# A change to a kernel

A Trainium2 kernel in raw Bass. Each change is traced through the code before it is run; then its result is given, and at the end why.

## The inputs

From the reference program:

~~~python
D_MODEL = 1024
BATCH = 1
SEQ = 256
DEPTH = 1
CHUNK = 64
CONV_CH = D_MODEL // 2
CONV_WIDTH = 31
RET_HEADS = 8
RET_DV = (D_MODEL // 2) // RET_HEADS
RET_DK = RET_DV // 2
D_MIX = CONV_CH + RET_HEADS * RET_DV
N_MEM = 256
XATTN_HEADS = 4
XATTN_HEAD_DIM = D_MODEL // XATTN_HEADS
D_FF = 4 * D_MODEL
ROPE_BASE = 10000.0
EPS = 1e-6
IN_SPLITS = (CONV_CH, CONV_CH, RET_HEADS * RET_DK, RET_HEADS * RET_DK, RET_HEADS * RET_DV, RET_HEADS * RET_DV)
D_IN = sum(IN_SPLITS)
BRANCH_WIDTH = D_MODEL // 2
N_BRANCHES = 3
SB_HEADS = 8
SB_HEAD_DIM = BRANCH_WIDTH // SB_HEADS
SB_BLOCK = 128
SGU_LEN = 128
SGU_GROUPS = 4
SGU_GROUP_DIM = BRANCH_WIDTH // SGU_GROUPS
CONV_WIDTH_2 = 3
MEM_TOKENS = 256
XA_HEADS = 4
XA_HEAD_DIM = D_MODEL // XA_HEADS
FFN_HIDDEN = ((8 * D_MODEL // 3 + 255) // 256) * 256
W_QKV = 3 * BRANCH_WIDTH
W_SGU = 2 * BRANCH_WIDTH
W_CONV = 3 * BRANCH_WIDTH
W_GATES = N_BRANCHES * D_MODEL
IN_COLS = W_QKV + W_SGU + W_CONV + W_GATES
def setup_inputs(seed=0):
    out = dict(first_inputs(seed))
    for name, value in second_inputs(seed + 1).items():
        if name != "x":
            out[name + "_2"] = value
    return out
def setup_inputs(seed=0):
    import zlib
    import numpy as np
    out = dict(_drawn_inputs(seed))
    spreads = {}
    factors = {'conv_ln_w': 4.416,
     'conv_ln_b': 5.527,
     'ret_gn_w': 5.472,
     'norm_xattn_w': 8.0,
     'norm_mem_w': 8.0,
     'norm_mix_g_2': 2.737,
     'sgu_ln_g_2': 8.0,
     'sgu_ln_b_2': 8.0,
     'b_spatial_2': 8.0,
     'norm_xa_g_2': 8.0,
     'mem_norm_g_2': 8.0,
     'norm_ffn_g_2': 14.987,
     'final_g_2': 8.046,
     'norm_mlp_w': 3.385}
    for name, (base, spread) in spreads.items():
        noise = np.random.default_rng([zlib.crc32(name.encode()), seed]).standard_normal(out[name].shape)
        drawn = base * np.exp(spread * noise) if base else spread * noise
        out[name] = __import__('jax').numpy.asarray(drawn.astype(out[name].dtype))
    for name, factor in factors.items():
        out[name] = (out[name] * factor).astype(out[name].dtype)
    return out
~~~

## The kernel

This version passes the check below. Parts that the changes do not touch are left out, as marked.

~~~python
from contextlib import ExitStack
import numpy as np
import concourse.bass as bass
from concourse import mybir
F32 = mybir.dt.float32
F32R = mybir.dt.float32r
I32 = mybir.dt.int32
ACT = mybir.ActivationFunctionType
ALU = mybir.AluOpType
AX_X = mybir.AxisListType.X
P = 128
D = 1024
S = 256
TB = S // P
KD = D // P
HALF = D // 2
# ... lines 17 to 22 left out
RET_HEADS, RET_DK, RET_DV, CHUNK = 8, 32, 64, 64
# ... lines 24 to 45 left out
I_CONV, I_QK, I_RV, I_RG = 0, 4, 6, 8
# ... lines 47 to 57 left out
N_SLABS = I_FF2 + 3 * G2
# ... lines 59 to 71 left out
    before = [i - RING if i >= RING else None for i in range(N_SLABS)]
    return place, uses, before
PLACE, USES, BEFORE = slab_places()
ROW_OF = {"conv_b": 0, "conv_ln_w": 4, "conv_ln_b": 8, "ret_gn_w": 12, "conv_w_2": 16}
ROWS_A = 16 + 4 * CONV3
COLS_G = len(GAIN_COLS) * KD
COLS = COLS_G + ROWS_A + 4 * CONV_W
# ... lines 79 to 102 left out
def build(nc, a, out):
    with ExitStack() as ctx:
        arena = ctx.enter_context(nc.sbuf_tensor("arena", [P, ARENA_WORDS], F32))
        cursor = [0]
        def at(name, shape, off, dt=F32):
            assert off + int(np.prod(shape[1:])) <= ARENA_WORDS, (name, off)
            return nc.alloc_sbuf_tensor_at(name, shape, dt, offset=ARENA + 4 * off)
        def new(name, shape, dt=F32):
            t = at(name, shape, cursor[0], dt)
            cursor[0] += -(-int(np.prod(shape[1:])) // 8) * 8
            return t
# ... lines 114 to 116 left out
        xx = new("xx", [P, KD, 2, S], F32R)
        xh, xl = xx[:, :, 0, :], xx[:, :, 1, :]
        kv0 = cursor[0]
# ... lines 120 to 136 left out
        cols_g, cols_a, cols_b = cols[:, 0:COLS_G], cols[:, COLS_G:COLS_G + ROWS_A], cols[:, COLS_G + ROWS_A:COLS]
        ident = new("ident", [P, P])
        ones = new("ones", [P, P])
        later = new("later", [P, P])
        earlier = new("earlier", [P, P])
        stat = new("stat", [P, 256])
        ln_g = new("ln_g", [P, HALF])
        ln_b = new("ln_b", [P, HALF])
        b_sp = new("b_sp", [P, SGU_GROUPS, P])
        ws_t = new("ws_t", [P, SGU_GROUPS, P])
        t0 = cursor[0]
        k_at, v_at = [(kv0 + 2 * D, kv0), (kv2, kv2 + 2 * D)], [(split0, split0 + 2 * D), (kv2 + 4 * D, kv2 + 6 * D)]
        k_split = [[at(f"k{b + 1}_{part}", [P, KD, NMEM], off, F32R) for part, off in zip("hl", k_at[b])] for b in range(2)]
        v_split = [[at(f"v{b + 1}_{part}", [P, 2, D], off, F32R) for part, off in zip("hl", v_at[b])] for b in range(2)]
# ... lines 151 to 157 stand in the diff
        mem_tok = at("mem_tok", [P, 2, D], mt0)
        m1 = cursor[0]
        sig1 = [at(f"sig1_{j}", [P, 2, S], m1 + 2 * S * j) for j in range(2)]
        rope_t = at("rope_t", [P, 4, TB, 256], kv0)
        dec = at("dec", [P, RET_HEADS, RET_COLS], xn0)
        s_dec = at("s_dec", [P, 2, RET_COLS], m1 + 2 * S)
        cursor[0] = m1 + 2 * S + 2 * RET_COLS
        dist_i = at("dist_i", [P, S], cursor[0], I32)
# ... lines 166 to 169 left out
        pos_i = new("pos_i", [P, TB], I32)
        pos_f = new("pos_f", [P, TB])
        freq = new("freq", [P, ROPE_HALF])
        qk = at("qk", [P, TB, HALF], kv0 + 2 * D)
# ... lines 174 to 180 stand in the diff
        q_h, q_l = new("q_h", [P, KD, S], F32R), new("q_l", [P, KD, S], F32R)
        prob = new("prob", [P, 2 * TB, NMEM])
        probT_h, probT_l = new("probT_h", [P, 2, 2, S], F32R), new("probT_l", [P, 2, 2, S], F32R)
        cursor[0] = t0
# ... lines 185 to 187 left out
        hg_sq = at("hg_sq", [P, TB, D], t0)
        ff_h = at("ff_h", [P, 4, S], split0, F32R)
        ff_l = at("ff_l", [P, 4, S], split0 + D, F32R)
# ... lines 191 to 218 left out
        r_mix, r_mem, r_mem2, r_xa, r_mlp, r_f, r_mix2, r_ff2 = (stats(2) for _ in range(8))
        xmax, xneg, xsum, xinv = stats(8), stats(8), stats(8), stats(8)
        r_mean, r_var, r_y, r_t = stats(16), stats(16), stats(16), stats(16)
        bn6, bn2 = stats(6 * TB), stats(2 * TB)
        ps = ctx.enter_context(nc.psum_tensor("ps", [P, 8, 512], F32))
        def tok(b):
            return ps[:, b, :]
        def feat(b):
            return ps[:, 4 + b, :]
        def blocks(x):
            return x.rearrange("p (t n) -> p t n", n=S)
        def sem(name):
            return ctx.enter_context(nc.semaphore(name))
        w_loaded = [sem(f"w_loaded{s}") for s in range(RING)]
        hi_done, lo_done, slab_used = sem("hi_done"), sem("lo_done"), sem("slab_used")
# ... lines 234 to 237 left out
        mix_hi, mix_lo, cols_loaded, ws_loaded = (sem(x) for x in ("mix_hi", "mix_lo", "cols_loaded", "ws_loaded"))
        x_loaded = [sem("x_loaded0"), sem("x_loaded1")]
        mem_loaded, mem_scales = sem("mem_loaded"), sem("mem_scales")
        pos_loaded, sgu_loaded = sem("pos_loaded"), sem("sgu_loaded")
# ... lines 242 to 248 stand in the diff
        norm_sq, norm_xn, norm_t, norm_hi, norm_lo = (sem(f"norm_{x}") for x in ("sq", "xn", "t", "hi", "lo"))
        pool_step = sem("pool_step")
        ang_ready, sincos_ready = sem("ang_ready"), sem("sincos_ready")
        sig_ready, u_ready, rg_ready, rv_ready, qk_ready = (sem(x) for x in ("sig_ready", "u_ready", "rg_ready", "rv_ready", "qk_ready"))
# ... lines 253 to 259 stand in the diff
        conv_out, conv_hi, conv_lo = sem("conv_out"), sem("conv_hi"), sem("conv_lo")
        k_ready, v_ready = sem("k_ready"), sem("v_ready")
        k1_hi, k1_lo, v1_lo, k2_lo, v2_lo = (sem(x) for x in ("k1_hi", "k1_lo", "v1_lo", "k2_lo", "v2_lo"))
        xq_hi, xp_hi = sem("xq_hi"), sem("xp_hi")
# ... lines 264 to 283 left out
        def _(sp):
            def load(i, src, step=0, wait_step=0):
                s = PLACE[i]
                if BEFORE[i] is not None:
                    sp.wait_ge(slab_used, BEFORE[i] + 1 + wait_step)
                dst = w_ring[:, s, :].rearrange("p (k n) -> p k n", n=src.shape[2])
                sp.dma_start(dst, src).then_inc(w_loaded[s], 16)
            def panel_a(w, col, n=256):
                return w.rearrange("(k p) n -> p k n", p=P)[:, :, col:col + n]
            def rows_b_form(w, row, col=0, n=D, nk=2):
                return w[row:row + nk * P, col:col + n].rearrange("(k p) n -> p k n", p=P)
            w_in = a["w_in"]
            ring0, ring1 = (w_ring[:, s, :].rearrange("p (k n) -> p k n", n=256) for s in range(2))
            x_t = a["x_t"].rearrange("(k p) t -> p k t", p=P)
            lead, rest = slice(0, P), slice(P, 2 * P)
            for m in range(4):
                k = slice(2 * m, 2 * m + 2)
                sp.dma_start(x_raw[:, k, :], x_t[:, k, :]).then_inc(chunk_loaded[m], 16)
                sp.dma_start(ring0[:, k, lead], panel_a(w_in, 0, P)[:, k, :]).then_inc(chunk_loaded[m], 16)
            for m in range(2):
                k = slice(4 * m, 4 * m + 4)
                sp.dma_start(ring0[:, k, rest], panel_a(w_in, P, P)[:, k, :]).then_inc(w_loaded[0], 16)
            sp.dma_start(ring1[:, :, lead], panel_a(w_in, HALF, P)).then_inc(second_loaded, 16)
            sp.dma_start(ring1[:, :, rest], panel_a(w_in, HALF + P, P)).then_inc(w_loaded[1], 16)
            load(I_CONV + 2, panel_a(w_in, 256))
            load(I_CONV + 3, panel_a(w_in, HALF + 256))
            for tb in range(TB):
                sp.dma_start(h[:, tb, :], a["x"][0, tb * P:(tb + 1) * P, :]).then_inc(x_loaded[tb], 16)
            for j in range(2):
                load(I_QK + j, rows_b_form(w_in, 512 * j, 2 * HALF, HALF, 4))
            sp.dma_start(mem_tok[:, :, :], a["mem"].rearrange("a (t p) d -> p (a t) d", p=P)).then_inc(mem_loaded, 16)
# ... lines 315 to 321 stand in the diff
                load(I_V1[j], rows_b_form(a["xkv_w"], 256 * j, D))
            sp.dma_start(ws_t[:, :, :], a["w_spatial_t"].rearrange("g s t -> s g t")).then_inc(ws_loaded, 16)
            for j in range(4):
                load(I_K1 + j, panel_a(a["xkv_w"], 256 * j))
            for j in range(4):
                load(I_K2 + j, panel_a(a["w_k_xa_2"].squeeze(0), 256 * j))
            for j in range(4):
                load(I_V2 + j, rows_b_form(a["w_v_xa_2"].squeeze(0), 256 * j))
            for j, k in enumerate(OUT1_ORDER):
                load(I_OUT1 + j, rows_b_form(a["w_out"], 256 * k))
# ... lines 332 to 337 left out
            with sp.Fori(0, G1) as g:
                for c in range(2):
                    load(I_FF1 + c, up[:, :, bass.ds(g * 512 + 256 * c, 256)], wait_step=4 * g)
                for c in range(2):
                    load(I_FF1 + 2 + c, down[:, bass.ds(g * 4 + 2 * c, 2), :], wait_step=4 * g)
# ... lines 343 to 375 left out
            with sp.Fori(0, 2) as t:
                for c in range(2, 6):
                    i = ff2_gate(c)
                    load(i, wg[:, :, bass.ds(t * 1024 + 256 * c, 256)], wait_step=12 * t)
                    load(i + 1, wu[:, :, bass.ds(t * 1024 + 256 * c, 256)], wait_step=12 * t)
                    load(i + 2, wd[:, bass.ds(t * 8 + 2 * c - 2, 2), :], wait_step=12 * t)
# ... lines 382 to 390 left out
        def _(pool):
# ... lines 392 to 398 left out
            pool.memset(ident[:, :], 0.0).then_inc(fill, 1)
# ... lines 400 to 415 left out
            def after(ins):
                count[0] += 1
                ins.then_inc(pool_step, 1)
                pool.wait_ge(pool_step, count[0])
            def memory_scales(use, r):
# ... lines 421 to 423 left out
                for n in range(3):
# ... lines 425 to 427 left out
                    ins = pool.tensor_tensor(r, pt[:, :], r, ALU.mult)
                    if n < 2:
                        after(ins)
                ins.then_inc(mem_scales, 1)
# ... lines 432 to 455 left out
            pool.wait_ge(s_dec_ready, RET_HEADS)
# ... lines 457 to 469 left out
        def _(pe):
# ... lines 471 to 478 left out
            def form_a(i, banks, xt, n=256, step=0, ready=None, low_ready=None):
                if i > 1:
                    pe.wait_ge(lo_done, weight_count(i) + step)
                wh, wl = slab(i, n)
                nk = SLAB // n
                for b in range(n // P):
                    for k in range(nk):
                        if i == 0 and b == 0 and k % 2 == 0:
                            pe.wait_ge(part_lo, k // 2 + 1)
                        if i == 0 and b == 1 and k % 4 == 0:
                            pe.wait_ge(*((lo_done, 1) if k else (part_lo, 5)))
                        if i == 1 and k == 0:
                            pe.wait_ge(*((lo_done, 2) if b else (part_lo, 6)))
                        if ready and b == 0:
                            ready(k)
                        c = slice(b * P, (b + 1) * P)
                        o = feat(banks[b // 2])[:, (b % 2) * S:(b % 2 + 1) * S]
                        if low_ready and b == 0:
                            pe.matmul(o, wh[:, k, c], xt[0][:, k, :], start=k == 0, stop=False)
                            pe.matmul(o, wl[:, k, c], xt[0][:, k, :], start=False, stop=False)
                            low_ready(k)
                            mm = pe.matmul(o, wh[:, k, c], xt[1][:, k, :], start=False, stop=k == nk - 1)
                        else:
                            mm = mm3(o, (wh[:, k, c], wl[:, k, c]), (xt[0][:, k, :], xt[1][:, k, :]), k == 0, k == nk - 1)
                mm.then_inc(slab_used, 1)
# ... lines 504 to 517 stand in the diff
                wh, wl = slab(i, n)
                nk = SLAB // n
                for kk in kks or range(nk):
                    for tb in tbs:
                        t = slice(tb * P, (tb + 1) * P)
                        for half in range(n // HALF):
                            c = slice(half * HALF, (half + 1) * HALF)
                            mm = mm3(tok(2 * tb + half) if n == D else None, (xt[0][:, k0 + kk, t], xt[1][:, k0 + kk, t]),
                                     (wh[:, kk, c], wl[:, kk, c]), first and kk == 0, last and kk == nk - 1)
                return mm
            def form_b_last(i, k0, xt, kks, half, last, step=0, cut=slice(0, HALF)):
                pe.wait_ge(lo_done, weight_count(i) + step)
                wh, wl = slab(i, D)
# ... lines 531 to 535 left out
            def form_b(i0, xt, order, ready, between, second=None):
                for j in range(2):
                    ready(order[j])
                    if second and j == 0:
                        form_b_rows(i0, 2 * order[0], xt, (0,), True, False)
                        second()
                        form_b_rows(i0, 2 * order[0], xt, (1,), True, False).then_inc(slab_used, 1)
                    else:
                        form_b_rows(i0 + j, 2 * order[j], xt, (0, 1), j == 0, False).then_inc(slab_used, 1)
# ... lines 545 to 550 left out
                form_b_rows(i0 + 2, 2 * order[2], xt, (1,), False, False, kks=(1,)).then_inc(slab_used, 1)
                form_b_last(i0 + 3, 2 * order[3], xt, (0, 1), 0, True).then_inc(half_done, 1)
                form_b_last(i0 + 3, 2 * order[3], xt, (0, 1), 1, True).then_inc(slab_used, 1)
            def form_b_half(i0, bank, xt, between=None):
                for j in range(2):
                    pe.wait_ge(lo_done, weight_count(i0 + j))
                    wh, wl = slab(i0 + j, HALF)
                    for kk in range(4):
                        k = 4 * j + kk
                        for tb in range(TB):
                            t = slice(tb * P, (tb + 1) * P)
                            mm = mm3(tok(bank + tb), (xt[0][:, k, t], xt[1][:, k, t]), (wh[:, kk, :], wl[:, kk, :]),
                                     k == 0, k == KD - 1)
                    mm.then_inc(slab_used, 1)
                    if between and j == 0:
                        between()
            def memory_transpose(n, src, ms):
                pe.wait_ge(norm_xn, 2 * n + 2)
                for m in ms:
# ... lines 570 to 575 left out
                    mm.then_inc(slab_used if n == N_MEM2 and m == 3 else norm_t, 1)
            def normed(n):
                pe.wait_ge(norm_lo, KD * (n + 1))
            def raw_transpose(n, tb, upd=None):
                first = {bank: k1 for bank, k0, k1 in raw_pieces(n, 0)}
                for m, (bank, k0, k1) in enumerate(raw_pieces(n, tb)):
                    if upd is not None:
                        pe.wait_ge(h_updated, 6 * upd + 2 * tb + m + 1)
                    if tb == 1 and bank in first:
                        pe.wait_ge(raw_lo, 16 * (n - R_XA) + first[bank])
# ... lines 586 to 598 left out
            def x_attention(b, i_q, i_o, ready, between):
# ... lines 600 to 651 left out
                form_b(i_o, (xh, xl), range(4), head, between, second)
            x_t, m_t = (xh, xl), (mem_h, mem_l)
            form_a(0, (0,), x_t, ready=lambda k: pe.wait_ge(mix_hi, k + 1), low_ready=lambda k: pe.wait_ge(mix_lo, k + 1))
            form_a(1, (1,), x_t)
            form_a(2, (2,), x_t)
            form_a(3, (3,), x_t)
            spread(ROW_MIX, tok(2))
            form_b_half(I_QK, 0, x_t)
            pe.wait_ge(row_ready, 1)
            def first_memory():
                pe.wait_ge(u_ready, 2)
# ... lines 663 to 685 stand in the diff
                if hd >= 4:
                    pe.wait_ge(s_dec_ready, hd - 3)
                else:
                    pe.wait_ge(v1_lo, hd + 1)
                r = slice(RET_DK * (hd % 4), RET_DK * (hd % 4 + 1))
                f = hd // 4
                pe.matmul(tok(hd % 4)[:, 0:S], qkT[r, 2 + f, 0:P], qkT[r, f, 0:S], start=True, stop=True)
                pe.matmul(tok(hd % 4)[:, S:S + P], qkT[r, 2 + f, P:S], qkT[r, f, P:S],
# ... lines 694 to 704 left out
            def keys(i, bank, xt):
                if i in (I_K1, I_K1 + 1):
                    pe.wait_ge(norm_lo, KD * (N_MEM2 + 1) - (6, 4)[i - I_K1])
# ... lines 708 to 725 left out
            def ret_transpose():
                pe.wait_ge(ry_ready, 1)
                for f in range(4):
                    for tb in range(TB):
                        mm = pe.transpose(feat(2 + f // 2)[:, (f % 2) * S + tb * P:(f % 2) * S + (tb + 1) * P],
                                          ry[:, tb, f * P:(f + 1) * P], ident[:, :])
                mm.then_inc(ry_t, 1)
            keys(I_K2 + 3, 1, m2_t)
            ret_transpose()
            pe.wait_ge(s_dec_ready, RET_HEADS)
            for j in range(4):
# ... lines 737 to 743 stand in the diff
                    mm = pe.matmul(feat(3 - 2 * tb)[:, 0:P], ones[:, :], c_acc[:, c, tb * P:(tb + 1) * P], start=c == 0, stop=c == 3)
                mm.then_inc(conv_mean, 1)
            pe.wait_ge(ret_lo, 1)
            pe.wait_ge(v2_lo, 2)
            form_b_rows(I_OUT1, 2 * OUT1_ORDER[0], x_t, (0,), True, False)
# ... lines 749 to 754 left out
            form_b_rows(I_OUT1, 2 * OUT1_ORDER[0], x_t, (1,), True, False).then_inc(slab_used, 1)
            spread(ROW_CONV, feat(2))
            form_b_rows(I_OUT1 + 1, 2 * OUT1_ORDER[1], x_t, (0, 1), False, False).then_inc(slab_used, 1)
# ... lines 758 to 764 left out
            form_b_rows(I_OUT1 + 2, 2 * OUT1_ORDER[2], x_t, (1,), False, False, kks=(1,)).then_inc(slab_used, 1)
            form_b_last(I_OUT1 + 3, 2 * OUT1_ORDER[3], x_t, (0, 1), 0, True).then_inc(half_done, 1)
            form_b_last(I_OUT1 + 3, 2 * OUT1_ORDER[3], x_t, (0, 1), 1, True).then_inc(slab_used, 1)
# ... lines 768 to 770 left out
            def mlp1(g, first=False, last=False):
# ... lines 772 to 784 left out
                if last:
# ... lines 786 to 791 left out
                    form_b_rows(i + 2, 0, u_t, (1,), False, False, step=step, kks=(1,)).then_inc(slab_used, 1)
                    form_b_last(i + 3, 2, u_t, (0, 1), 0, True, step=step).then_inc(half_done, 1)
                    form_b_last(i + 3, 2, u_t, (0, 1), 1, True, step=step).then_inc(slab_used, 1)
                else:
                    for c in range(2):
                        pe.wait_ge(ff_lo, two + c + 1)
                        form_b_rows(i + 2 + c, 2 * c, u_t, (0, 1), first and c == 0, False, step=step).then_inc(slab_used, 1)
# ... lines 799 to 859 left out
            pe.wait_ge(ug_in, 2)
# ... lines 861 to 877 left out
            for n, br in enumerate(BRANCH_ORDER):
                for half in range(2):
# ... lines 880 to 883 left out
                    for j in range(2):
                        if r > 0:
                            pe.wait_ge(gate_in, 2 * r - 1 + j)
# ... lines 887 to 896 left out
            form_b(I_OUT2, x_t, range(4), lambda s: pe.wait_ge(merged_lo, 1 + s // 2),
# ... lines 898 to 911 left out
            def glu_out(i, done, first=False, step=0):
                pe.wait_ge(glu_lo, done)
                form_b_rows(i, 0, (ff_h, ff_l), (0, 1), first, False, step=step).then_inc(slab_used, 1)
# ... lines 915 to 931 left out
            form_b_last(N_SLABS - 2, 0, (ff_h, ff_l), (0, 1), 1, False).then_inc(slab_used, 1)
            form_b_last(N_SLABS - 1, 2, (ff_h, ff_l), (0, 1), 1, True, cut=slice(0, S)).then_inc(quarter_done, 1)
            wh, wl = slab(N_SLABS - 1, D)
            for kk in range(2):
                mm = mm3(feat(3)[:, 0:S], (ff_h[:, 2 + kk, P:S], ff_l[:, 2 + kk, P:S]), (wh[:, kk, D - S:D], wl[:, kk, D - S:D]), kk == 0, kk == 1)
            mm.then_inc(slab_used, 1)
        @block.scalar
        def _(act):
            count = [0]
            def after(ins):
                count[0] += 1
                ins.then_inc(act_step, 1)
                act.wait_ge(act_step, count[0])
            def hi(i, turn=0):
                s = PLACE[i]
                act.wait_ge(w_loaded[s], 16 * (USES[i] + 1 + (s == 0)) + 16 * turn)
                act.activation(w_hi[:, s, :], w_ring[:, s, :], ACT.Copy).then_inc(hi_done, 1)
# ... lines 949 to 953 left out
            def memory_rows(n, src, r):
                act.wait_ge(mem_scales, n + 1)
                for tb in range(TB):
                    act.activation(src[:, tb, :], src[:, tb, :], ACT.Copy, scale=r[:, tb:tb + 1]).then_inc(norm_xn, 1)
            def memory_split_hi(n, dst, ks=range(KD)):
                for k in ks:
                    if k % 2 == 0:
                        act.wait_ge(*((slab_used, I_M2 + 1) if n == N_MEM2 and k == 6 else (norm_t, 4 * n + k // 2 + 1)))
                    c = KD * (C_MEM + n) + k
                    act.activation(dst[:, k, :], feat(memory_bank(n, k // 2))[:, (k % 2) * S:(k % 2 + 1) * S], ACT.Copy, scale=cols_g[:, c:c + 1]).then_inc(norm_hi, 1)
            def raw_split_hi(n, tb, which=range(4)):
                for m, (bank, k0, k1) in enumerate(raw_pieces(n, tb)):
# ... lines 966 to 968 left out
                    for k in range(k0, k1):
                        act.activation(xh[:, k, tb * P:(tb + 1) * P], ps[:, bank, (k - k0) * P:(k - k0 + 1) * P], ACT.Copy,
                                       scale=cols_g[:, KD * n + k:KD * n + k + 1]).then_inc(raw_hi, 1)
            def row_copy(m, bank):
                act.wait_ge(row_t, m + 1)
                act.activation(r_row[:, 0, :], bank[:, 0:S], ACT.Copy).then_inc(row_ready, 1)
            def used_slab(i):
                act.wait_ge(slab_used, i + 1)
# ... lines 977 to 992 left out
            for m in range(4):
                act.wait_ge(chunk_loaded[m], 32)
                q = slice(2 * m, 2 * m + 2)
                act.activation(high[0][:, q, lead], ring[0][:, q, lead], ACT.Copy).then_inc(part_hi, 1)
                for k in (2 * m, 2 * m + 1):
                    act.activation(xh[:, k, :], x_raw[:, k, :], ACT.Copy, scale=cols_g[:, KD * R_MIX + k:KD * R_MIX + k + 1]).then_inc(mix_hi, 1)
            act.wait_ge(w_loaded[0], 32)
            for m in range(2):
                q = slice(4 * m, 4 * m + 4)
                act.activation(high[0][:, q, rest], ring[0][:, q, rest], ACT.Copy).then_inc(hi_done if m else part_hi, 1)
            act.wait_ge(second_loaded, 16)
            act.activation(high[1][:, :, lead], ring[1][:, :, lead], ACT.Copy).then_inc(part_hi, 1)
            act.wait_ge(w_loaded[1], 16)
            act.activation(high[1][:, :, rest], ring[1][:, :, rest], ACT.Copy).then_inc(hi_done, 1)
# ... lines 1007 to 1014 left out
            def gate_sigmoid(j):
                act.wait_ge(sig_in, j + 1)
# ... lines 1017 to 1020 left out
            act.wait_ge(mix_lo, KD)
# ... lines 1022 to 1030 left out
            for tb in range(TB):
                act.activation(qk[:, tb, :], tok(tb), ACT.Copy, scale=r_mix[:, tb:tb + 1]).then_inc(qk_ready, 1)
# ... lines 1033 to 1035 left out
            memory_split_hi(N_MEM, mem_h, range(4, KD))
            used_slab(I_RV + 1)
            for tb in range(TB):
                act.activation(rv[:, tb, :], tok(2 + tb), ACT.Copy, scale=r_mix[:, tb:tb + 1]).then_inc(rv_ready, 1)
            hi(10)
            act.wait_ge(dist_set, 1)
            act.wait_ge(norm_sq, 2 * Q_MEM + 2)
            for hd in range(RET_HEADS):
                act.activation(dec[:, hd, :], dist[:, :], ACT.Exp, scale=float(LOG_G[hd])).then_inc(dec_ready, 1)
            for b in range(2):
# ... lines 1046 to 1057 stand in the diff
                norm_square(mem2_tok, tb, Q_MEM2, mem2_sq[:, tb, :])
            hi(14)
            memory_rows(N_MEM2, mem2_tok, r_mem2)
            act.wait_ge(norm_sq, 2 * Q_MEM2 + 2)
            memory_split_hi(N_MEM2, mem2_h, range(4))
            hi(15)
            memory_split_hi(N_MEM2, mem2_h, range(4, KD))
            hi(16)
            def keys(i, j, bank):
                used_slab(i + j)
                k = kT if i == I_K1 else k_split[1][0]
                act.activation(k[:, 2 * j:2 * j + 2, :], blocks(feat(bank)), ACT.Copy).then_inc(k_ready, 1)
            def values(b, last):
                used_slab(last)
                for m in range(2):
                    for half in range(2):
                        act.activation(v_split[b][0][:, m, half * HALF:(half + 1) * HALF], tok(2 * m + half), ACT.Copy).then_inc(v_ready, 1)
# ... lines 1075 to 1080 left out
            hi(22)
            act.wait_ge(ry_centred, 1)
            act.activation(ry_sq[:, :, :], ry[:, :, :], ACT.Square).then_inc(ry_squared, 1)
            keys(I_K2, 1, 1)
            hi(23)
# ... lines 1086 to 1094 stand in the diff
            act.activation(k_split[0][0][:, :, :], kT[:, :, :], ACT.Copy).then_inc(k1_hi, 1)
            hi(27)
            hi(28)
            values(1, I_V2 + 3)
            def conv_square(tb):
# ... lines 1100 to 1106 left out
            for tb in range(TB):
                t = slice(tb * P, (tb + 1) * P)
                act.wait_ge(conv_normed, tb + 1)
                for c in range(4):
                    ins = act.activation(c_out[:, c, t], c_acc[:, c, t], ACT.Silu, bias=cols_a[:, ROW_OF["conv_ln_b"] + c:ROW_OF["conv_ln_b"] + c + 1],
                                         scale=cols_a[:, ROW_OF["conv_ln_w"] + c:ROW_OF["conv_ln_w"] + c + 1])
                    ins.then_inc(conv_out, 1)
                act.wait_ge(conv_out, 4 * tb + 4)
                act.activation(xh[:, 0:4, t], c_out[:, :, t], ACT.Copy).then_inc(conv_hi, 1)
            boundary(R_XA, Q_XA, I_Q1)
            def x_attention(b, i_q, i_o):
                def q(j):
                    used_slab(i_q + j)
                    act.activation(q_h[:, 2 * j:2 * j + 2, :], blocks(feat(j)), ACT.Copy).then_inc(xq_hi, 1)
# ... lines 1121 to 1125 left out
                def p_t(hd):
# ... lines 1127 to 1129 left out
                    act.activation(probT_h[:, hd % 2, :, :], blocks(feat(hd)), ACT.Copy).then_inc(xp_hi, 1)
                def out_hi(hd):
                    act.wait_ge(xo_ready, 4 * b + hd + 1)
                    act.activation(xh[:, 2 * hd:2 * hd + 2, :], blocks(feat(hd)), ACT.Copy).then_inc(xo_hi, 1)
# ... lines 1134 to 1155 left out
            def mlp1(g, first=False, splits=True):
                step = 0 if first else 4 * g
                two = 0 if first else 2 * g
                for c in range(2):
                    act.wait_ge(slab_used, I_FF1 + c + 1 + step)
                    if not splits and c == 1:
# ... lines 1162 to 1164 left out
                        act.activation(ff_h[:, 2:4, :], blocks(ff_r[:, 1, :]), ACT.Square).then_inc(ff_hi, 1)
                    else:
                        if not first:
                            act.wait_ge(relu_sq, two - 1 + c)
                        act.activation(blocks(ff_s[:, c, :]), ps[:, 4 + 2 * c:6 + 2 * c, S:2 * S], ACT.Copy).then_inc(up_part, 1)
                        act.wait_ge(relu_sq, two + c + 1)
                        act.activation(ff_h[:, 2 * c:2 * c + 2, :], blocks(ff_u[:, c, :]), ACT.Copy).then_inc(ff_hi, 1)
# ... lines 1172 to 1209 left out
            def sb_split(p):
                act.wait_ge(sb_out, p + 1)
                act.activation(y_h[0][:, p, :], tok(2)[:, 0:S], ACT.Copy).then_inc(sb_hi, 1)
# ... lines 1213 to 1232 left out
            for tb in range(TB):
                act.activation(v2[:, tb, :], tok(tb), ACT.Copy, scale=r_mix2[:, tb:tb + 1]).then_inc(sbv_ready, 1)
            hi(I_ZV)
            for j in range(2):
                act.wait_ge(ug_in, j + 1)
# ... lines 1238 to 1241 left out
            for tb in range(TB):
                act.activation(vg[:, tb, :], tok(2 + tb), ACT.Gelu, scale=r_mix2[:, tb:tb + 1]).then_inc(vg_ready, 1)
# ... lines 1244 to 1250 left out
            act.activation(y_h[1][:, :, :], ug[:, :, :], ACT.Copy).then_inc(yb_hi, 1)
# ... lines 1252 to 1337 left out
        def _(dve):
            count = [0]
            def after(ins):
                count[0] += 1
                ins.then_inc(dve_step, 1)
                dve.wait_ge(dve_step, count[0])
# ... lines 1344 to 1353 left out
            def memory_split_lo(n, hi_t, lo_t, ks=range(KD)):
                for k in ks:
                    dve.wait_ge(norm_hi, KD * n + k - k % 2 + 2)
                    c = KD * (C_MEM + n) + k
                    dve.scalar_tensor_tensor(lo_t[:, k, :], feat(memory_bank(n, k // 2))[:, (k % 2) * S:(k % 2 + 1) * S], cols_g[:, c:c + 1],
                                             hi_t[:, k, :].bitcast(F32), ALU.mult, ALU.subtract).then_inc(norm_lo, 1)
            def raw_split_lo(n, tb, which=range(4)):
                t = slice(tb * P, (tb + 1) * P)
                for m, (bank, k0, k1) in enumerate(raw_pieces(n, tb)):
# ... lines 1363 to 1365 left out
                    for k in range(k0, k1):
                        dve.scalar_tensor_tensor(xl[:, k, t], ps[:, bank, (k - k0) * P:(k - k0 + 1) * P], cols_g[:, KD * n + k:KD * n + k + 1],
                                                 xh[:, k, t].bitcast(F32), ALU.mult, ALU.subtract).then_inc(raw_lo, 1)
# ... lines 1369 to 1372 left out
            def scales_on_diagonal(r):
                for tb in range(TB):
                    dve.tensor_scalar(diag[:, tb, :], ident[:, :], r[:, tb:tb + 1], None, ALU.mult).then_inc(diag_ready, 1)
            def row_of_scales(n):
                return r_row[:, n, :].unsqueeze(1).broadcast_to([P, 2, S])
            def update(upd, last_slab, scale=None):
                def add(tb, part, parts):
# ... lines 1380 to 1383 left out
                    else:
                        dve.wait_ge(slab_used, last_slab + 1)
# ... lines 1386 to 1388 left out
                    if scale is None:
                        ins = dve.tensor_tensor(h[:, tb, c], new, h[:, tb, c], ALU.add)
                    else:
                        ins = dve.scalar_tensor_tensor(h[:, tb, c], new, scale[:, tb:tb + 1], h[:, tb, c], ALU.mult, ALU.add)
                    ins.then_inc(h_updated, 1)
# ... lines 1394 to 1398 left out
            def boundary(n, upd, last_slab, use, r, nxt):
# ... lines 1400 to 1408 left out
                if n == R_XA:
                    dve.wait_ge(k1_hi, 1)
                    dve.tensor_tensor(k_split[0][1][:, :, :], kT[:, :, :], k_split[0][0][:, :, :].bitcast(F32), ALU.subtract).then_inc(k1_lo, 1)
# ... lines 1412 to 1416 left out
            for m in range(4):
                q = slice(2 * m, 2 * m + 2)
                dve.wait_ge(part_hi, m + 1)
                dve.tensor_tensor(low[0][:, q, lead], ring[0][:, q, lead], high[0][:, q, lead].bitcast(F32), ALU.subtract).then_inc(part_lo, 1)
                for k in (2 * m, 2 * m + 1):
                    dve.wait_ge(mix_hi, k + 1)
                    dve.scalar_tensor_tensor(xl[:, k, :], x_raw[:, k, :], cols_g[:, KD * R_MIX + k:KD * R_MIX + k + 1],
                                             xh[:, k, :].bitcast(F32), ALU.mult, ALU.subtract).then_inc(mix_lo, 1)
            for m in range(2):
                q = slice(4 * m, 4 * m + 4)
                dve.wait_ge(*((hi_done, 1) if m else (part_hi, 5)))
                dve.tensor_tensor(low[0][:, q, rest], ring[0][:, q, rest], high[0][:, q, rest].bitcast(F32), ALU.subtract).then_inc(lo_done if m else part_lo, 1)
            for b, n in enumerate((lead, rest)):
                dve.wait_ge(*((hi_done, 2) if b else (part_hi, 6)))
                dve.tensor_tensor(low[1][:, :, n], ring[1][:, :, n], high[1][:, :, n].bitcast(F32), ALU.subtract).then_inc(lo_done if b else part_lo, 1)
# ... lines 1432 to 1438 left out
            def scaled_gate(j):
                dve.wait_ge(slab_used, 2 * j + 2)
                dve.wait_ge(row_ready, 1)
                dve.tensor_tensor(sig1[j][:, :, :], blocks(feat(2 * j + 1)), row_of_scales(0), ALU.mult).then_inc(sig_in, 1)
                dve.wait_ge(tables_ready, 2 + ROPE_HALF)
                dve.tensor_tensor(u_pad[:, 2 * j:2 * j + 2, CONV_W - 1:], blocks(feat(2 * j)), row_of_scales(0), ALU.mult).then_inc(u_scaled, 1)
# ... lines 1445 to 1454 left out
            def conv(n):
                for m in range(done[0], min(done[0] + n, len(order))):
# ... lines 1457 to 1460 left out
                    if k == 0:
                        bias = cols_a[:, ROW_OF["conv_b"] + c:ROW_OF["conv_b"] + c + 1]
                        ins = dve.tensor_scalar(c_acc[:, c, :], win, tap, bias, ALU.mult, ALU.add)
                    else:
                        dve.wait_ge(conv_step, prev + 1)
                        ins = dve.scalar_tensor_tensor(c_acc[:, c, :], win, tap, c_acc[:, c, :], ALU.mult, ALU.add)
                    ins.then_inc(conv_step, 1)
# ... lines 1468 to 1479 left out
            dve.tensor_tensor(both, both, cols_g[:, KD * C_F:KD * (C_F + 1)], ALU.mult).then_inc(gain_product, 1)
            memory_split_lo(N_MEM, mem_h, mem_l, range(4))
            dve.wait_ge(sincos_ready, 1)
            dve.wait_ge(qk_ready, 2)
# ... lines 1484 to 1492 left out
            dve.tensor_tensor(res[:, :, :, 0, :], t[0], t[1], ALU.subtract)
            after(dve.tensor_tensor(res[:, :, :, 1, :], t[2], t[3], ALU.add))
            dve.sem_inc(rope_ready, 2)
            lo(9)
            memory_split_lo(N_MEM, mem_h, mem_l, range(4, KD))
            lo(10)
            conv(12)
            def ret_decay(hd):
                dve.wait_ge(ret_s, hd + 1)
                dve.wait_ge(dec_ready, hd + 1)
                if hd >= 2:
# ... lines 1504 to 1512 stand in the diff
                        dve.wait_ge(v_ready, 4 * b + 2 * m + half + 1)
                        c = slice(half * HALF, (half + 1) * HALF)
                        dve.tensor_tensor(v_split[b][1][:, m, c], tok(2 * m + half), v_split[b][0][:, m, c].bitcast(F32), ALU.subtract).then_inc(done, 1)
            def k_lo(j):
# ... lines 1517 to 1526 stand in the diff
            dve.sem_inc(mem_scales, 1)
            conv(8)
            lo(14)
            conv(5)
# ... lines 1531 to 1533 left out
            memory_split_lo(N_MEM2, mem2_h, mem2_l, range(4, KD))
# ... lines 1535 to 1544 left out
            dve.wait_ge(ret_pv, RET_HEADS)
# ... lines 1546 to 1549 left out
            after(dve.tensor_scalar(r_mean, r_mean, -1.0 / RET_DV, None, ALU.mult))
            for tb in range(TB):
                after(dve.tensor_tensor(ry[:, tb, :].rearrange("p (g e) -> p g e", e=RET_DV), heads[tb],
                                        r_mean[:, H8[tb]].unsqueeze(2).broadcast_to([P, RET_HEADS, RET_DV]), ALU.add))
            dve.sem_inc(ry_centred, 1)
            lo(22)
            conv(2)
            k_lo(1)
            dve.wait_ge(ry_squared, 1)
            all_heads = [x[:, :, :].rearrange("p t (g e) -> p (t g) e", e=RET_DV) for x in (ry, ry_sq)]
# ... lines 1560 to 1579 stand in the diff
            conv(len(order))
            lo(27)
            value_rests(1, v2_lo)
            for tb in range(TB):
                t = slice(tb * P, (tb + 1) * P)
                dve.wait_ge(conv_mean, tb + 1)
                dve.scalar_tensor_tensor(c_acc[:, :, t], feat(3 - 2 * tb)[:, 0:P].unsqueeze(1).broadcast_to([P, 4, P]), -1.0 / HALF,
# ... lines 1587 to 1593 left out
            for tb in range(TB):
                t = slice(tb * P, (tb + 1) * P)
                dve.tensor_tensor(c_acc[:, :, t], c_acc[:, :, t], feat(2)[:, t].unsqueeze(1).broadcast_to([P, 4, P]), ALU.mult).then_inc(conv_normed, 1)
            lo(29)
            for tb in range(TB):
                t = slice(tb * P, (tb + 1) * P)
                dve.wait_ge(conv_hi, tb + 1)
                dve.tensor_tensor(xl[:, 0:4, t], c_out[:, :, t], xh[:, 0:4, t].bitcast(F32), ALU.subtract).then_inc(conv_lo, 1)
# ... lines 1602 to 1604 left out
            def x_attention(b, i_o):
# ... lines 1606 to 1615 left out
                def out_lo(hd):
                    dve.wait_ge(xo_hi, 4 * b + hd + 1)
                    f = slice(2 * hd, 2 * hd + 2)
                    dve.tensor_tensor(xl[:, f, :], blocks(feat(hd)), xh[:, f, :].bitcast(F32), ALU.subtract).then_inc(xo_lo, 1)
                def q_lo(j):
                    dve.wait_ge(xq_hi, 4 * b + j + 1)
                    f = slice(2 * j, 2 * j + 2)
                    dve.tensor_tensor(q_l[:, f, :], blocks(feat(j)), q_h[:, f, :].bitcast(F32), ALU.subtract).then_inc(xq_ready, 1)
                def p_lo(hd):
                    dve.wait_ge(xp_hi, 4 * b + hd + 1)
                    dve.tensor_tensor(probT_l[:, hd % 2, :, :], blocks(feat(hd)), probT_h[:, hd % 2, :, :].bitcast(F32), ALU.subtract).then_inc(xpT_ready, 1)
# ... lines 1627 to 1654 left out
            def mlp1(g, first=False, splits=True):
                step = 0 if first else 4 * g
                two = 0 if first else 2 * g
                for c in range(2):
# ... lines 1659 to 1661 left out
                    else:
                        dve.wait_ge(up_part, two + c + 1)
                        own = ps[:, 4 + 2 * c:6 + 2 * c, 0:S]
                        dve.tensor_tensor(blocks(ff_s[:, c, :]), own, blocks(ff_s[:, c, :]), ALU.add).then_inc(up_sum, 1)
# ... lines 1666 to 1670 left out
                    dve.tensor_tensor(ff_l[:, f, :], blocks(ff_u[:, c, :]), ff_h[:, f, :].bitcast(F32), ALU.subtract).then_inc(ff_lo, 1)
# ... lines 1672 to 1705 left out
            for j in range(4):
                if j == 0:
                    dve.wait_ge(row_ready, 2)
                dve.wait_ge(slab_used, I_SBQK + j + 1)
# ... lines 1710 to 1718 left out
            for j in range(2):
                dve.wait_ge(slab_used, I_ZU + j + 1)
                dve.tensor_tensor(ug[:, 2 * j:2 * j + 2, :], blocks(feat(j)), row_of_scales(0), ALU.mult).then_inc(ug_in, 1)
# ... lines 1722 to 1803 left out
            for k in range(CONV3):
                for c in range(4):
                    tap, win = cols_a[:, tap3 + 4 * k + c:tap3 + 4 * k + c + 1], y3_pad[:, c, k:k + S]
                    if k == 0:
                        ins = dve.tensor_scalar(acc3[:, c, :], win, tap, None, ALU.mult)
                    else:
                        ins = dve.scalar_tensor_tensor(acc3[:, c, :], win, tap, acc3[:, c, :], ALU.mult, ALU.add)
# ... lines 1811 to 1829 left out
            for n in range(BRANCHES):
                for half in range(2):
# ... lines 1832 to 1852 left out
                    if n == 0:
                        for j in range(2):
                            ins = dve.tensor_tensor(m[:, 2 * j:2 * j + 2, :], blocks(feat(2 + j)), sig2[:, 2 * j:2 * j + 2, :], ALU.mult)
# ... lines 1856 to 1974 left out
~~~

## The check

Each version is built for the chip and then run in the instruction-level simulator with its race detector on. The run must end, and the outputs must be finite and agree with the reference within bounds. A version can fail by a data race, a semaphore race, a deadlock, NaN or inf, wrong values, a read of memory that it has not written, or a refusal by the build. The simulator fills memory that was never written with NaN and refuses most reads of bytes that still belong to an earlier tile.

## Change 1, to the kernel above

~~~diff
--- before.py
+++ after.py
@@ -151,7 +151,7 @@
         u_pad = new("u_pad", [P, 4, CONV_W - 1 + S])
         c_acc = new("c_acc", [P, 4, S])
         x_raw = at("x_raw", [P, KD, S], xn0)
-        rgs = new("rgs", [P, 4, S])
+        rgs = new("rgs", [P, TB, HALF])
         mt0 = cursor[0]
         qkT = new("qkT", [P, 4, S])
         rv = new("rv", [P, TB, HALF])
@@ -174,7 +174,6 @@
         ry = at("ry", [P, TB, HALF], kv0 + 2 * D)
         qkr = at("qkr", [P, TB, HALF], kv0 + 3 * D)
         ry_sq = at("ry_sq", [P, TB, HALF], kv0 + 3 * D)
-        retT = at("retT", [P, 4, S], kv0 + 3 * D)
         c_sq = at("c_sq", [P, 4, S], t0)
         c_out = at("c_out", [P, 4, S], t0)
         cursor[0] = t0
@@ -242,7 +241,7 @@
         gain_loaded, gain_used = sem("gain_loaded"), sem("gain_used")
         raw_t, raw_hi, raw_lo, hg_ready, h_scaled = sem("raw_t"), sem("raw_hi"), sem("raw_lo"), sem("hg_ready"), sem("h_scaled")
         diag_ready, row_t, row_ready = sem("diag_ready"), sem("row_t"), sem("row_ready")
-        sig_in, rg_in, ug_in, gate_in, glu_in_ready = (sem(x) for x in ("sig_in", "rg_in", "ug_in", "gate_in", "glu_in_ready"))
+        sig_in, ug_in, gate_in, glu_in_ready = (sem(x) for x in ("sig_in", "ug_in", "gate_in", "glu_in_ready"))
         fill, const_ready, tables_ready, dist_set = sem("fill"), sem("const_ready"), sem("tables_ready"), sem("dist_set")
         ws_masked, pad3_ready = sem("ws_masked"), sem("pad3_ready")
         act_step, dve_step = sem("act_step"), sem("dve_step")
@@ -253,7 +252,7 @@
         rope_ready, qk_t, qkT_ready = sem("rope_ready"), sem("qk_t"), sem("qkT_ready")
         ret_s, dec_ready, s_dec_ready, ret_pv = sem("ret_s"), sem("dec_ready"), sem("s_dec_ready"), sem("ret_pv")
         ry_centred, ry_squared, ry_ready, ry_t = sem("ry_centred"), sem("ry_squared"), sem("ry_ready"), sem("ry_t")
-        ret_ready, ret_hi, ret_lo = sem("ret_ready"), sem("ret_hi"), sem("ret_lo")
+        ret_hi, ret_lo = sem("ret_hi"), sem("ret_lo")
         conv_step = sem("conv_step")
         conv_mean, conv_centred = sem("conv_mean"), sem("conv_centred")
         conv_squared, conv_var, conv_normed = sem("conv_squared"), sem("conv_var"), sem("conv_normed")
@@ -315,7 +314,7 @@
             for j in range(2):
                 load(I_RV + j, rows_b_form(w_in, 512 * j, 3 * HALF, HALF, 4))
             for j in range(2):
-                load(I_RG + j, panel_a(w_in, 4 * HALF + 256 * j))
+                load(I_RG + j, rows_b_form(w_in, 512 * j, 4 * HALF, HALF, 4))
             for j in range(4):
                 if j == 3:
                     load(I_M2, a["mem_2"].rearrange("a (t p) d -> p (a t) d", p=P))
@@ -504,14 +503,15 @@
             def form_a_pair(i, bank, step=0, ready=(), low_ready=None):
                 pe.wait_ge(lo_done, weight_count(i) + step)
                 wh, wl = slab(i, 256)
-                for b in range(2):
-                    o = feat(bank + b)
-                    for k in range(KD):
+                for k in range(KD):
+                    if ready:
+                        ready(k)
+                    for b in range(2):
                         c = slice(b * P, (b + 1) * P)
-                        if ready and b == 0:
-                            ready(k)
-                        mm = pe.matmul(o, wh[:, k, c], xx[:, k, :, :].rearrange("p e t -> p (e t)"), start=k == 0, stop=False)
-                        mm = pe.matmul(o[:, 0:S], wl[:, k, c], xx[:, k, 0, :], start=False, stop=k == KD - 1)
+                        pe.matmul(feat(bank + b), wh[:, k, c], xx[:, k, :, :].rearrange("p e t -> p (e t)"), start=k == 0, stop=False)
+                    for b in range(2):
+                        c = slice(b * P, (b + 1) * P)
+                        mm = pe.matmul(feat(bank + b)[:, 0:S], wl[:, k, c], xx[:, k, 0, :], start=False, stop=k == KD - 1)
                 mm.then_inc(slab_used, 1)
             def form_b_rows(i, k0, xt, tbs, first, last, step=0, n=D, kks=None):
                 pe.wait_ge(lo_done, weight_count(i) + step)
@@ -663,23 +663,23 @@
                 memory_transpose(N_MEM, mem_tok, (0, 1))
             form_b_half(I_RV, 2, x_t, first_memory)
             memory_transpose(N_MEM, mem_tok, (2, 3))
-            form_a(I_RG, (0,), x_t)
-            pe.wait_ge(qk_ready, 2)
-            pe.wait_ge(rope_ready, 2)
-            for f in range(4):
-                for tb in range(TB):
-                    mm = pe.transpose(tok(f // 2)[:, (f % 2) * S + tb * P:(f % 2) * S + (tb + 1) * P],
-                                      qkr[:, tb, f * P:(f + 1) * P], ident[:, :])
-                if f % 2:
-                    mm.then_inc(qk_t, 1)
-            form_a(I_RG + 1, (1,), x_t)
+            def rotated_turn():
+                pe.wait_ge(qk_ready, 2)
+                pe.wait_ge(rope_ready, 2)
+                for f in range(4):
+                    for tb in range(TB):
+                        mm = pe.transpose(tok(f // 2)[:, (f % 2) * S + tb * P:(f % 2) * S + (tb + 1) * P],
+                                          qkr[:, tb, f * P:(f + 1) * P], ident[:, :])
+                    if f % 2:
+                        mm.then_inc(qk_t, 1)
+            form_b_half(I_RG, 4, x_t, rotated_turn)
             pe.wait_ge(qkT_ready, 2)
             pe.wait_ge(rv_ready, 2)
             for j in range(4):
                 pe.wait_ge(norm_lo, 2 * j + 2)
                 form_b_rows(I_V1[j], 2 * j, m_t, (0, 1), j == 0, j == 3).then_inc(slab_used, 1)
                 if j == 2:
-                    pe.wait_ge(rg_in, 2)
+                    pe.wait_ge(rg_ready, 2)
                     normed(N_MEM)
                     memory_transpose(N_MEM2, w_ring[:, PLACE[I_M2], :].rearrange("p (t n) -> p t n", n=D), range(4))
             def ret_scores(hd):
@@ -737,7 +737,7 @@
                 form_b_rows(I_V2 + j, 2 * j, m2_t, (0, 1), j == 0, j == 3).then_inc(slab_used, 1)
             pe.wait_ge(const_ready, 3)
             pe.wait_ge(conv_step, 4 * CONV_W)
-            pe.wait_ge(ret_ready, 1)
+            pe.wait_ge(ret_lo, 1)
             pe.wait_ge(k2_lo, 4)
             for tb in range(TB):
                 for c in range(4):
@@ -1046,12 +1046,10 @@
                 act.wait_ge(qk_t, b + 1)
                 act.activation(qkT[:, 2 * b:2 * b + 2, :], blocks(tok(b)), ACT.Copy).then_inc(qkT_ready, 1)
             hi(11)
-            def gate_silu(j):
-                act.wait_ge(rg_in, j + 1)
-                act.activation(rgs[:, 2 * j:2 * j + 2, :], rgs[:, 2 * j:2 * j + 2, :], ACT.Silu).then_inc(rg_ready, 1)
-            gate_silu(0)
             hi(12)
-            gate_silu(1)
+            used_slab(I_RG + 1)
+            for tb in range(TB):
+                act.activation(rgs[:, tb, :], feat(tb), ACT.Silu, scale=r_mix[:, tb:tb + 1]).then_inc(rg_ready, 1)
             mem2_tok = w_ring[:, PLACE[I_M2], :].rearrange("p (t n) -> p t n", n=D)
             act.wait_ge(w_loaded[PLACE[I_M2]], 16 * (USES[I_M2] + 1 + (PLACE[I_M2] == 0)))
             for tb in range(TB):
@@ -1086,9 +1084,11 @@
             keys(I_K2, 2, 0)
             hi(24)
             keys(I_K2, 3, 1)
+            act.wait_ge(ry_t, 1)
+            for f in range(4):
+                w = cols_a[:, ROW_OF["ret_gn_w"] + f:ROW_OF["ret_gn_w"] + f + 1]
+                act.activation(xh[:, 4 + f, :], feat(2 + f // 2)[:, (f % 2) * S:(f % 2 + 1) * S], ACT.Copy, scale=w).then_inc(ret_hi, 1)
             hi(25)
-            act.wait_ge(ret_ready, 1)
-            act.activation(xh[:, 4:8, :], retT[:, :, :], ACT.Copy).then_inc(ret_hi, 1)
             hi(26)
             act.wait_ge(ret_lo, 1)
             act.wait_ge(k_ready, 4)
@@ -1504,9 +1504,6 @@
                     dve.wait_ge(ret_pv, hd - 1)
                 sc = RET_DK ** -0.5
                 dve.scalar_tensor_tensor(s_dec[:, hd % 2, :], tok(hd % 4)[:, 0:RET_COLS], sc, dec[:, hd, :], ALU.mult, ALU.mult).then_inc(s_dec_ready, 1)
-            def scaled_gate_ret(j):
-                dve.wait_ge(slab_used, I_RG + j + 1)
-                dve.tensor_tensor(rgs[:, 2 * j:2 * j + 2, :], blocks(feat(j)), row_of_scales(0), ALU.mult).then_inc(rg_in, 1)
             def value_rests(b, done):
                 for m in range(2):
                     for half in range(2):
@@ -1517,10 +1514,8 @@
                 dve.wait_ge(k_ready, 4 + j + 1)
                 f = slice(2 * j, 2 * j + 2)
                 dve.tensor_tensor(k_split[1][1][:, f, :], blocks(feat(j % 2)), k_split[1][0][:, f, :].bitcast(F32), ALU.subtract).then_inc(k2_lo, 1)
-            scaled_gate_ret(0)
             lo(11)
             conv(4)
-            scaled_gate_ret(1)
             lo(12)
             conv(2)
             token_scales(Q_MEM2, r_mem2)
@@ -1560,20 +1555,20 @@
             after(dve.tensor_reduce(r_var, all_heads[1], AX_X, ALU.add))
             after(dve.tensor_scalar(r_var, r_var, 1.0 / RET_DV, EPS, ALU.mult, ALU.add))
             rsqrt(r_var, r_y, r_t)
-            dve.tensor_tensor(all_heads[0], all_heads[0], r_y.unsqueeze(2).broadcast_to([P, 2 * RET_HEADS, RET_DV]), ALU.mult).then_inc(ry_ready, 1)
+            after(dve.tensor_tensor(all_heads[0], all_heads[0], r_y.unsqueeze(2).broadcast_to([P, 2 * RET_HEADS, RET_DV]), ALU.mult))
+            dve.wait_ge(rg_ready, 2)
+            dve.tensor_tensor(ry[:, :, :], ry[:, :, :], rgs[:, :, :], ALU.mult).then_inc(ry_ready, 1)
             lo(23)
             k_lo(2)
             lo(24)
             conv(10)
             k_lo(3)
-            dve.wait_ge(ry_t, 1)
-            dve.wait_ge(rg_ready, 2)
             for f in range(4):
+                dve.wait_ge(ret_hi, f + 1)
                 w = cols_a[:, ROW_OF["ret_gn_w"] + f:ROW_OF["ret_gn_w"] + f + 1]
-                ins = dve.scalar_tensor_tensor(retT[:, f, :], feat(2 + f // 2)[:, (f % 2) * S:(f % 2 + 1) * S], w, rgs[:, f, :], ALU.mult, ALU.mult)
-            ins.then_inc(ret_ready, 1)
-            dve.wait_ge(ret_hi, 1)
-            dve.tensor_tensor(xl[:, 4:8, :], retT[:, :, :], xh[:, 4:8, :].bitcast(F32), ALU.subtract).then_inc(ret_lo, 1)
+                ins = dve.scalar_tensor_tensor(xl[:, 4 + f, :], feat(2 + f // 2)[:, (f % 2) * S:(f % 2 + 1) * S], w,
+                                               xh[:, 4 + f, :].bitcast(F32), ALU.mult, ALU.subtract)
+            ins.then_inc(ret_lo, 1)
             lo(25)
             conv(9)
             lo(26)
~~~

### Trace

1. The hunks in order.
 - `rgs` becomes `[P, TB, HALF]`; `retT`, `rg_in` and `ret_ready` go.
 - The `I_RG` slabs load in row form, 4 x 512 words.
 - `form_a_pair` moves k outside b and alternates `feat(bank)` and `feat(bank + 1)`.
 - The gate projection becomes `form_b_half(I_RG, 4, x_t, rotated_turn)`; PE's memory wait changes to `rg_ready` 2, and the wait before the conv means to `ret_lo` 1.
 - ACT applies Silu straight from `feat(tb)`, and writes `xh[:, 4 + f, :]` from `feat(2 + f // 2)` with `ret_hi` +1 per f.
 - DVE loses `scaled_gate_ret`, multiplies `ry` by `rgs`, and writes `xl[:, 4 + f, :]` from PSUM after `ret_hi >= f + 1`.

2. Shapes and columns. `rgs` is 4 x 256 = 1024 words before and 2 x 512 = 1024 after, so later offsets stay put. The gate's columns begin after 512 + 512 + 256 + 256 + 512 = 2048 = `4 * HALF`. Slab j=0 takes rows 0 to 511 and j=1 rows 512 to 1023, matching `k = 4 * j + kk`. A slab is 4 x 512 = 2048 words, the same as 8 x 256. The operands agree.

3. Gate projection. `tok(4 + tb)` is `ps[:, 4 + tb, :]`, which is `feat(tb)`. Start falls at k=0 and stop at k=7, with one group per bank. `rotated_turn` runs after j=0 and writes `tok(0)` and `tok(1)`, banks 0 and 1, so the open groups in banks 4 and 5 keep their bits. `slab_used` still rises by two. Does the earlier write of bank 5 meet an old reader? `first_memory` has waited `u_ready` 2, after the first gates. The body of `memory_bank` is left out, so the location of the memory transposes cannot be fully checked; the printed lines show no conflict.

4. Gate reader. ACT's `used_slab(I_RG + 1)` waits for the last matmul of both banks. For tb=0 it reads bank 4 and for tb=1 bank 5, with `r_mix[:, tb:tb + 1]` a per-token, per-partition scale, as the token layout requires. PE waits `rg_ready` 2 before the second memory's transposes. ACT reaches the Silu after `hi(12)`, and PE needs slabs up to 12 before that wait. Nothing on that chain needs the memory transposes, so there is no cycle. The deleted `rg_in` has no remaining printed wait.

5. `form_a_pair`. At k=0 both wide matmuls start their own banks, then both narrow ones add to columns 0:S. At k=7 the last narrow matmul is followed by `slab_used` +1. Sums within each bank keep their order. Bank `bank + 1` is now first written after `ready(0)` instead of after all eight. Could it still hold a raw transpose? `raw_pieces` and the calls are left out; no finding rests on this.

6. Retention algebra. `ry` has heads in 64-column groups and `rgs` has the same 512 columns in the same order. The first multiply goes through `after`, then `rg_ready` 2 is waited for, then the second multiply increments `ry_ready`. The old result was ry^T x w x g^T, the new one (ry x g)^T x w: equal apart from rounding. PE's `ret_transpose` waits `ry_ready` 1, so the gated `ry` is the one turned.

7. The new split. PE fills `feat(2)`, bank 6, with f=0 in columns 0:256 and f=1 in 256:512; `feat(3)`, bank 7, holds f=2 and f=3. `ry_t` covers all eight transposes. ACT then issues, with nothing between them:
 - f=0 reads bank 6, `ret_hi` becomes 1;
 - f=1 reads bank 6, `ret_hi` becomes 2;
 - f=2 reads bank 7, `ret_hi` becomes 3;
 - f=3 reads bank 7, `ret_hi` becomes 4.
 DVE's f=0 waits for `ret_hi` 1 and reads `feat(2)` columns 0:256. At that value ACT's f=1 is free to be reading `feat(2)` columns 256:512. What orders ACT's f=1 against DVE's f=0?

8. Searching for that order. DVE's preceding work is `lo(24)`, `conv(10)` and `k_lo(3)`. `k_lo(3)` waits `k_ready` 8, an increment ACT makes before its `ry_t` wait, hence before f=0 and f=1. No DVE wait in front of its f=0 covers ACT's second read, and ACT waits for nothing from DVE between f=0 and f=1. The pair is unordered in both directions. DVE's f=1 waits for 2 and is safe on bank 6, though ACT's f=2 runs on bank 7. DVE's f=2 waits for 3 and reads bank 7 while ACT's f=3 may read bank 7: the same gap again.

9. Do two reads of different columns count? The Trainium skill's PSUM page says ScalarE and VectorE may not access one bank within the same quadrant together, reads against reads and disjoint columns included; the hardware raises `PSUM_COLLISION` and returns wrong data. Both operands span 128 partitions, so all four quadrants coincide. `memory_split_lo` has the same layout of two k per bank and waits `KD * n + k - k % 2 + 2`, so both ACT reads of the bank finish before DVE enters. The new wait `f + 1` lacks that rounding.

10. Likelihood of overlap. `k_lo(3)` can run on DVE while PE performs the eight transposes. DVE can then be waiting when ACT increments `ret_hi` to 1, just before ACT reads the same bank for f=1. The overlap is a natural schedule, not a remote one.

11. Remaining places. Each `xl` slice reads its `xh` slice after the matching increment. `ret_lo` rises on DVE's last f, and both PE's conv means in banks 7 and 5 and its later projection wait for it. ACT's `hi(25)` follows its four copies and DVE's `lo(25)` follows its four, so no cycle appears. Without `retT`, nothing printed reads its bytes under that name.

12. Weighing. The algebra, layout, counts and gate path hold. The fault met is the pair of unordered accesses to bank 6, repeated on bank 7, between ACT's odd f and DVE's even f. Values and progress would otherwise be sound, so the forecast is a PSUM bank conflict reported as a data race.

Verdict before the run: it fails with a data race (chance of passing: 10 in 100).

### Result

The version failed with a data race.

~~~text
PsumBankConflict: PSUM bank conflict (core 0): DVE READ(ps) and the earlier Activation READ(ps) both use PSUM bank 6, partitions 0-31, and nothing orders them: the earlier instruction is Activation instruction #101 and engine DVE is only synchronized with Activation instructions through #100.
Prior Instruction I-6044 : ACT Activation out=[dt.float32r@xx_52_set+2560:[[4096, 128], [1, 256]]] in=[dt.float32@ps_set+3328:[[4096, 128], [1, 256]], 0, dt.float32@cols_64_set+85:[[224, 128], [1, 1]], 0] func=ActivationFunctionType.Copy  update:S[ret_hi]++1
Current Instruction I-7264 : DVE TensorScalarPtr wait:S[ret_hi]>=1 out=[dt.float32r@xx_52_set+2304:[[4096, 128], [1, 256]]] in=[dt.float32@ps_set+3072:[[4096, 128], [1, 256]], dt.float32@cols_64_set+84:[[224, 128], [1, 1]], dt.float32@xx_52_set+2048:[[4096, 128], [1, 256]]] op0=AluOpType.mult reverse0=False op1=AluOpType.subtract reverse1=False apply_transpose=False is_tensor_scalar_addr=False is_scalar_tensor_tensor=True is_tensor_tensor_scan=False negate_second_output=False 
~~~

## Trying a fix

Steps 7 to 9 found this fault: DVE I-7264 (f=0, columns from 3072) waits only `ret_hi` 1, while ACT I-6044 (f=1, columns from 3328), which raises `ret_hi` to 2, reads bank 6 too. f=2 and f=3 repeat it on bank 7. The wait needs rounding up to both ACT reads of a bank.

~~~diff
--- before.py
+++ after.py
@@ -1565,5 +1565,5 @@
             k_lo(3)
             for f in range(4):
-                dve.wait_ge(ret_hi, f + 1)
+                dve.wait_ge(ret_hi, f - f % 2 + 2)
                 w = cols_a[:, ROW_OF["ret_gn_w"] + f:ROW_OF["ret_gn_w"] + f + 1]
                 ins = dve.scalar_tensor_tensor(xl[:, 4 + f, :], feat(2 + f // 2)[:, (f % 2) * S:(f % 2 + 1) * S], w,
~~~

The waits become 2, 2, 4, 4. ACT makes four increments in order, so each DVE read of a bank follows both ACT reads there, and no wait asks for more than arrives. ACT needs nothing from DVE between its four copies, so no cycle appears. What remains is a second fault hidden behind the first, such as in `form_a_pair` with bank `bank + 1`, the memory transposes or the `rgs` path, whose neighbours are partly left out. Chance of passing: 84 in 100.

The patched version passed the check.

The pass confirms that the waits of 2, 2, 4, 4 end the conflict on bank 6 and leave none on bank 7, and the check found no second fault; the patched version was not run on a chip. The patch cures the fault. It gives up the overlap of DVE's even f with ACT's odd f in one bank, the very overlap that is forbidden, and no part of the change. The printed lines show no other place to mend.

## Why change 1 failed

The deciding rule stands in the Trainium skill's PSUM page: two engines must not access one bank and quadrant together, read against read and disjoint columns included. By that page a chip would be harmed whenever the reads overlap in time: error 1004 and mostly wrong data in the colliding reads.

Before the change DVE alone read these two banks at this point, after `ry_t`; ACT split `retT` from SBUF after `ret_ready`.

The trace in hindsight. The forecast before the run was right. Step 8 decided it, and step 9 supplied the rule and the rounded wait in `memory_split_lo`. The message confirms the bank 6 pair; the bank 7 pair of step 8 was not reported in a run of its own, and the patched version closes it with a wait of 4 at f=2. Steps 3 and 5 left doubts resting on the omitted bodies of `memory_bank` and `raw_pieces`. The patched version, which differs only in this wait, passed, so those doubts caused no failure in the check. Step 10's estimate of overlap was a guess that the outcome did not need, since the checker asks for order.

To carry over. When a split is moved to read PSUM directly on ScalarE and then VectorE, count the semaphore per bank and quadrant. Every access by one engine must be ordered, before or after, against every access by the other to the same bank and quadrant, even of other columns. Where the first engine reads a bank several times without waiting for the second, the second must wait for the last of those reads.
